# A change to a kernel

A Trainium2 kernel in raw Bass. Each change is traced through the code before it is run; then its result is given, and at the end why.

## The inputs

From the reference program:

~~~python
D_MODEL = 1024
BATCH = 1
SEQ = 512
DEPTH = 2
N_HEADS = D_MODEL // 128
HEAD_DIM = 64
ATTN_W = N_HEADS * 2 * HEAD_DIM
CONV_CH = D_MODEL
CONV_K = 31
D_FF = ((8 * D_MODEL // 3 + 255) // 256) * 256
NUM_BUCKETS = 32
MAX_DISTANCE = 128
Q_BLOCK = 128
N_BRANCH = 2
MIX_IN = 3 * ATTN_W + 2 * CONV_CH + N_BRANCH * D_MODEL
N_MOD = 9
EPS = 1e-6
kernel_name = "hybrid_diffattn_conformer_conv_macaron_adaln"
_drawn_inputs = setup_inputs
def setup_inputs(seed: int = 0) -> dict:
    key = jax.random.key(seed)
    ks = jax.random.split(key, 32)
    def nrm(k, shape, scale):
        return jax.random.normal(k, shape, jnp.float32) * scale
    def gain(k, shape):
        return 1.0 + 0.05 * jax.random.normal(k, shape, jnp.float32)
    L, D = DEPTH, D_MODEL
    return {
        "x": nrm(ks[0], (BATCH, SEQ, D), 1.0),
        "c": nrm(ks[1], (BATCH, D), 1.0),
        "ffn1_norm": gain(ks[2], (L, D)),
        "ffn1_w_in": nrm(ks[3], (L, D, 2 * D_FF), D ** -0.5),
        "ffn1_w_out": nrm(ks[4], (L, D_FF, D), D_FF ** -0.5),
        "mix_norm": gain(ks[5], (L, D)),
        "w_mix_in": nrm(ks[6], (L, D, MIX_IN), D ** -0.5),
        "lambda_q1": nrm(ks[7], (L, HEAD_DIM), 0.1),
        "lambda_k1": nrm(ks[8], (L, HEAD_DIM), 0.1),
        "lambda_q2": nrm(ks[9], (L, HEAD_DIM), 0.1),
        "lambda_k2": nrm(ks[10], (L, HEAD_DIM), 0.1),
        "subln_gain": gain(ks[11], (L, 2 * HEAD_DIM)),
        "w_attn_branch": nrm(ks[12], (L, ATTN_W, D), ATTN_W ** -0.5),
        "conv_dw": nrm(ks[13], (L, CONV_K, CONV_CH), CONV_K ** -0.5),
        "conv_dw_bias": nrm(ks[14], (L, CONV_CH), 0.02),
        "conv_ln_gain": gain(ks[15], (L, CONV_CH)),
        "conv_ln_bias": nrm(ks[16], (L, CONV_CH), 0.02),
        "w_conv_branch": nrm(ks[17], (L, CONV_CH, D), CONV_CH ** -0.5),
        "w_mix_out": nrm(ks[18], (L, D, D), D ** -0.5),
        "ffn2_norm": gain(ks[19], (L, D)),
        "ffn2_w_in": nrm(ks[20], (L, D, 2 * D_FF), D ** -0.5),
        "ffn2_w_out": nrm(ks[21], (L, D_FF, D), D_FF ** -0.5),
        "ada_w": nrm(ks[22], (L, D, N_MOD * D), 0.5 * D ** -0.5),
        "ada_b": nrm(ks[23], (L, N_MOD * D), 0.02),
        "rel_bias": nrm(ks[24], (N_HEADS, NUM_BUCKETS), 0.5),
        "final_norm": gain(ks[25], (D,)),
    }
def setup_inputs(seed=0):
    import zlib
    import numpy as np
    out = dict(_drawn_inputs(seed))
    spreads = {}
    factors = {'ffn1_norm': 5.051,
     'mix_norm': 4.316,
     'lambda_q1': 5.259,
     'lambda_k1': 59.56,
     'lambda_q2': 8.0,
     'lambda_k2': 8.0,
     'subln_gain': 6.356,
     'conv_dw_bias': 8.0,
     'conv_ln_gain': 6.245,
     'conv_ln_bias': 28.801,
     'ffn2_norm': 5.474}
    for name, (base, spread) in spreads.items():
        noise = np.random.default_rng([zlib.crc32(name.encode()), seed]).standard_normal(out[name].shape)
        drawn = base * np.exp(spread * noise) if base else spread * noise
        out[name] = __import__('jax').numpy.asarray(drawn.astype(out[name].dtype))
    for name, factor in factors.items():
        out[name] = (out[name] * factor).astype(out[name].dtype)
    return out
~~~

## The kernel

This version passes the check below. Parts that the changes do not touch are left out, as marked.

~~~python
import math
from contextlib import ExitStack
import numpy as np
import concourse.bass as bass
from concourse import mybir
from concourse.bass import ds
F32 = mybir.dt.float32
F32R = mybir.dt.float32r
ACT = mybir.ActivationFunctionType
AX = mybir.AxisListType
ALU = mybir.AluOpType
P = 128
D = 1024
TOK = 512
DEPTH = 2
HEADS = D // 128
HD = 64
CK = 31
# ... lines 19 to 24 left out
KT = D // P
FT = FF // P
QB = TOK // P
NMOD = 9
# ... lines 29 to 40 left out
    out, at = {}, 0
# ... lines 42 to 47 left out
AUXN = 3 + 2
AUX_NORM = (0, 1, AUXN - 1)
AUX_MEAN, AUX_VAR = 2, 3
RSN = 3 + 1
RS_NORM = (0, 1, RSN - 1)
RS_VAR = 2
UNITS = 3 * KT + KT
UNIT_NORM = (0, KT, UNITS - KT)
UNIT_LN = 2 * KT
ZERO_FFN1, ZERO_CONV, ZERO_LN, ZERO_MO, ZERO_FFN2, ZEROS = 1, 2, 3, 4, 5, 5
LN_MEAN, LN_VAR = 2, 4
ENTRY_SPLITS = {2: 0, 3: 1}
# ... lines 60 to 63 left out
PC_DWB, PC_LNG, PC_LNB, PC_SUB, PC_ADA = 24, 32, 40, 48, 49
PC = PC_ADA + NMOD * KT
# ... lines 66 to 81 left out
def build(nc, a, onehot, out):
    ctx = ExitStack()
    names = {}
    def sem(name):
        if name not in names:
            names[name] = ctx.enter_context(nc.semaphore(name))
        return names[name]
    place = [(nc.sbuf_base + 31) // 32 * 32]
    def at(name, shape, dt, offset=None):
        size = int(np.prod(shape[1:])) * 4
        if offset is None:
            offset = place[0]
            place[0] += (size + 31) // 32 * 32
        assert offset + size <= nc.sbuf_usable_end - 64, name
        return nc.alloc_sbuf_tensor_at(name, shape, dt, offset=offset)
    KB = 1024
    X = at("x_res", [P, KT, TOK], F32)
    h0 = place[0]
    HHI = at("h_hi", [P, KT, TOK], F32R)
    HLO = at("h_lo", [P, KT, TOK], F32R)
    r0 = place[0]
    place[0] += 96 * KB
    raw = [at(f"w_raw{s}", [P, 8, P], F32) for s in range(2)]
    whi = [at(f"w_hi{s}", [P, 8, P], F32R) for s in range(2)]
    wlo = [at(f"w_lo{s}", [P, 8, P], F32R) for s in range(2)]
    SQ = at("squares", [P, TOK], F32)
    SSUM = at("running_sum", [P, TOK], F32)
    RSTD = at("rstd", [P, TOK], F32)
    t0 = place[0]
    T = [at(f"scaled{i}", [P, TOK], F32) for i in range(2)]
# ... lines 112 to 117 left out
    ACC = at("ada_acc", [P, D], F32)
    OT = at("o_t", [P, TOK], F32)
    ACCT = at("ada_acc_turned", [P, D], F32, raw_at)
    RED = at("ada_group_sums", [P, D // 32], F32)
    SELG = at("group_select", [P, P], F32)
    BT = at("bias_tile", [P, TOK], F32)
    ident = at("ident", [P, P], F32)
    invd = at("inv_d", [P, P], F32)
    PT = at("params", [P, DEPTH * PC], F32)
    PT2 = at("params2", [P, 2 * KT], F32)
    CA = at("c_act", [P, KT], F32)
    MODC = at("modulation", [P, DEPTH * NMOD * KT], F32)
# ... lines 130 to 135 stand in the diff
    spare = at("spare", [P, 1], F32)
    eps = at("eps", [P, 1], F32)
    root_warm = at("root_warm", [P, 1], F32)
    minus_half = at("minus_half", [P, 1], F32)
    osum = at("o_square_sum", [P, QB], F32)
    ovar = at("o_variance", [P, QB], F32)
    orstd = at("o_rstd", [P, QB], F32)
# ... lines 143 to 156 left out
    GA = at("gate_a", [P, KT, TOK], F32, r0 + 48 * KB)
    MHI = at("merged_hi", [P, KT, TOK], F32R, r0 + 48 * KB)
    MLO = at("merged_lo", [P, KT, TOK], F32R, r0)
    ph = r0 + 64 * KB
    QT = at("q_t", [P, TOK], F32, ph)
    KTT = at("k_t", [P, TOK], F32, ph + 2 * KB)
    VT = at("v_t", [P, TOK], F32, ph + 4 * KB)
    V = at("v", [P, QB, P], F32, ph + 6 * KB)
    WT = at("weights_t", [P, QB, TOK], F32, ph + 8 * KB)
    GB = at("gate_b", [P, KT, TOK], F32, ph)
    CLO = at("conv_lo", [P, KT, TOK], F32R, ph + 16 * KB)
    PR = [[at(f"probs{par}_{m}", [P, (3 + par) * P], F32, ph + 16 * KB + par * 3 * KB + m * (3 + par) * 512)
           for m in range(2)] for par in range(2)]
# ... lines 170 to 175 stand in the diff
    PV = [at(f"param_rows{l}", [P, P], F32, s0 + 512 * l) for l in range(DEPTH)]
    PV2 = at("param_rows2", [P, P], F32, s0 + 1024)
    OH = at("onehot_sb", [P, TOK + P], F32, s0 + 1536)
# ... lines 179 to 182 left out
    ACC0 = at("ada_acc_first", [P, 2 * D], F32, raw_at)
    BR = at("bias_row", [P, TOK + P], F32, s0 + 12448)
    CWR = at("tap_rows", [P, DEPTH, D], F32, h0)
    YO = at("y_rows", [P, QB, D], F32, r0)
    bank = [ctx.enter_context(nc.psum_tensor(f"bank{i}", [P, TOK], F32)) for i in range(8)]
    G = bank[0:2]
    S = bank[2:4]
    TP = bank[4:6]
    O = bank[6]
    AUX = bank[7]
# ... lines 193 to 196 left out
    X2, C2, GA2, GB2 = flat(X), flat(C), flat(GA), flat(GB)
# ... lines 198 to 200 left out
    BD = nc.dram_tensor("bias_rows", [HEADS + 1, P * (TOK + P)], F32, kind="Internal")
    w_in = [a["ffn1_w_in"].rearrange("l (k p) f -> p (l k) f", p=P), a["ffn2_w_in"].rearrange("l (k p) f -> p (l k) f", p=P)]
    w_out = [a["ffn1_w_out"].rearrange("l (k p) f -> p (l k) f", p=P), a["ffn2_w_out"].rearrange("l (k p) f -> p (l k) f", p=P)]
    w_mix = a["w_mix_in"].rearrange("l (k p) f -> p (l k) f", p=P)
    w_ab = a["w_attn_branch"].rearrange("l (k p) f -> p (l k) f", p=P)
# ... lines 206 to 211 stand in the diff
    w_lo = [sem(f"w_lo_done{s}") for s in range(2)]
    w_used = [sem(f"w_used{s}") for s in range(2)]
    acc_read = [sem(f"acc_read{b}") for b in range(2)]
    @block.sync
    def _(sp):
        def slab(pair, slot, src, n=8):
            sp.wait_ge(w_lo[slot], pair)
# ... lines 219 to 234 stand in the diff
                with sp.Fori(0, FT) as i:
                    p = pair + PAIR0[f"ffn{w + 1}_in"] + i
                    slab(p, 0, cols(w_in[w], l * KT, 8, i * P))
                    slab(p, 1, cols(w_in[w], l * KT, 8, i * P + FF))
                with sp.Fori(0, KT // 2) as i:
                    for m in range(6):
                        p = pair + PAIR0[f"ffn{w + 1}_out"] + i * 3 + m // 2
# ... lines 242 to 244 left out
                with sp.Fori(0, HEADS) as h:
                    for m in range(6):
                        slab(pair + PAIR0["mix"] + h * 3 + m // 2, m % 2, cols(w_mix, l * KT, 8, h * P + m * D))
# ... lines 248 to 253 left out
        for half in range(2):
            for t in range(QB):
                sp.wait_ge(sem("y_ready"), (half + 1) * KT // 2)
                c0 = half * (D // 2)
                sp.dma_start(out[0, t * P:(t + 1) * P, c0:c0 + D // 2], YO[:, t, c0:c0 + D // 2]).then_inc(sem("y_out"), 16)
        sp.wait_ge(sem("y_out"), 16 * 2 * QB)
        for s in range(2):
            sp.wait_ge(w_raw[s], 16 * (DEPTH * PAIRS + 1))
    @block.gpsimd
    def _(pool):
        pool.memset(ident[:, :], 0.0).then_inc(sem("ident0"), 1)
        pool.memset(invd[:, :], 1.0 / D).then_inc(sem("consts"), 1)
        pool.memset(eps[:, :], EPS).then_inc(sem("consts"), 1)
        pool.memset(minus_half[:, :], -0.5).then_inc(sem("minus_half"), 1)
        pool.wait_ge(sem("ident0"), 1)
        pool.affine_select(out=ident[:, :], in_=ident[:, :], compare_op=ALU.not_equal, fill=1.0, base=0,
# ... lines 270 to 275 stand in the diff
            pool.dma_start(ADA0[:, k, 0:D], w_ada[:, k, 0:D]).then_inc(sem(f"ada0_shift{k}"), 16)
        for l in range(DEPTH):
            for n, name in enumerate(("lambda_q1", "lambda_k1", "lambda_q2", "lambda_k2")):
                pool.dma_start(LV[:, l, n, :], bass.AP(a[name].tensor, l * HD, [[0, P], [1, HD]]))\
                    .then_inc(sem("lambda_in"), 16)
        def ada_chunk(layer, m, seq):
            for k in range(KT):
                if k < 4:
                    pool.wait_ge(sem("acc_parts"), seq)
                else:
                    pool.wait_ge(sem("ada_step"), seq * KT + (k - 3))
                pool.dma_start(ada_raw[k % 4][:, :], w_ada[:, ds(layer * KT + k, 1), ds(m * D, D)].rearrange("p o f -> p (o f)"))\
# ... lines 288 to 294 stand in the diff
            with pool.Fori(0, CHUNKS_IN[0]) as g:
# ... lines 296 to 302 stand in the diff
                    .then_inc(sem("o_rstd"), 1)
            if l + 1 < DEPTH:
                with pool.Fori(0, CHUNKS_IN[1]) as g:
                    pool.wait_ge(acc_read[1], l * USES + USE0["mo"])
                    ada_chunk(l + 1, g, l * NMOD + CHUNK_SEQ["ffn2_in"] + g)
        for i in range(4):
# ... lines 309 to 314 stand in the diff
            act.activation(whi[slot][:, 0:n, :], raw[slot][:, 0:n, :], ACT.Copy).then_inc(w_hi[slot], 1)
        def root(aux, unit, scale=1.0):
            act.activation(root_warm[:, :], eps[:, :], ACT.Sqrt)
            act.wait_ge(sem("aux_ready"), aux + 1)
            act.wait_ge(sem("unit_t"), unit)
            act.activation(RSTD[:, :], AUX[:, :], ACT.Sqrt, bias=eps[:, 0:1], scale=scale).then_inc(sem("aux_read"), 1)
        def unit_split(u, b, first, hi, func, scale, bias):
            act.wait_ge(sem("unit_t"), u + 1)
            act.wait_ge(sem("unit_lo"), u if first else u - 1)
            act.activation(F[b][:, :], T[b][:, :], func, bias=bias, scale=scale).then_inc(sem("unit_f"), 1)
            act.activation(hi, T[b][:, :], func, bias=bias, scale=scale).then_inc(sem("unit_hi"), 1)
        def unit_hi(u, b, hi, bias=0.0):
# ... lines 327 to 339 stand in the diff
            act.activation(tile(HHI2, j), tile(X2, j), ACT.Copy, scale=AC[:, n % 3, ds(j, 1)]).then_inc(sem("plain_hi"), 1)
        def square_x(bank_use, t, n8, j):
            act.wait_ge(acc_read[t], bank_use + 1)
            act.wait_ge(sem("ssum_add"), n8 + j)
            act.activation(SQ[:, :], tile(X2, j), ACT.Square).then_inc(sem("sq_ready"), 1)
        act.dma_start(PV2[KT:2 * KT, :], a["c"][0, :].rearrange("(r c) -> r c", c=P)).then_inc(sem("rows2_in"), 16)
        act.dma_start(PV2[0:KT, :], a["final_norm"].rearrange("(r c) -> r c", c=P)).then_inc(sem("rows2_in"), 16)
# ... lines 347 to 384 stand in the diff
            act.dma_start(BT[:, :], src).then_inc(sem("bt_in"), 16)
        for l in range(DEPTH):
# ... lines 387 to 396 stand in the diff
                act.wait_ge(sem("first_s"), l * 2 + w + 1)
                act.activation(SHI[:, 0, :], F[0][:, :], ACT.Copy).then_inc(sem("s_hi"), 1)
                def ffn_tile(i, split=True, gate=G[0]):
# ... lines 400 to 403 left out
                    act.wait_ge(acc_read[0], u)
                    act.activation(T[0][:, :], gate[:, :], ACT.Tanh, scale=0.5).then_inc(sem("g_tanh"), 1)
                    w_hi_part(p + 1, 1)
# ... lines 407 to 412 stand in the diff
                    act.wait_ge(sem("lam_dots"), 2 * DEPTH)
                    act.wait_ge(sem("br_again"), 16)
                    act.activation(lam_exp[:, :], lam_dot[:, :], ACT.Exp).then_inc(sem("lam_exps"), 1)
# ... lines 416 to 427 left out
                def weights(i, hh):
                    act.wait_ge(sem("t_ready"), hh * 4 + (QB - i))
                    act.activation(WT[:, 0:i + 1, i * P:(i + 1) * P],
                                   TP[i % 2][:, 0:(i + 1) * P].rearrange("p (j t) -> p j t", t=P),
                                   ACT.Copy).then_inc(sem("wt_ready"), 1)
                def head_squares(hh):
# ... lines 434 to 437 left out
                    act.wait_ge(sem("o_squared"), (hh + 1) * QB)
                    act.activation(ovar[:, :], osum[:, :], ACT.Identity, bias=eps[:, 0:1], scale=1.0 / P).then_inc(sem("o_var"), 1)
                def head_scale(hh):
                    act.wait_ge(sem("o_rstd"), hh + 1)
                    for t in range(QB):
                        act.activation(OT[:, t * P:(t + 1) * P], O[:, t * P:(t + 1) * P], ACT.Copy,
                                       scale=orstd[:, t:t + 1]).then_inc(sem("o_scaled"), 1)
                def head_hi(hh, hi):
                    act.wait_ge(sem("o_turned"), hh + 1)
                    act.activation(hi, AUX[:, :], ACT.Copy, scale=subg[:, ds(l, 1)]).then_inc(sem("ao_hi"), 1)
                def mix(h, first):
# ... lines 449 to 451 left out
                    def exps(i):
                        par, si, n = i % 2, hh * 4 + (QB - 1 - i), (i + 1) * P
                        for m in range(2):
                            act.wait_ge(sem("max_done"), si * 2 + (m + 1))
                            act.activation(PR[par][m][:, 0:n], PR[par][m][:, 0:n], ACT.Exp, bias=nmx[:, par, m:m + 1],
                                           scale=-1.0, accum_out=rsum[:, par, m:m + 1]).then_inc(sem("exp_done"), 1)
                    def first_map(i):
                        par, si, n = i % 2, hh * 4 + (QB - 1 - i), (i + 1) * P
                        act.wait_ge(sem("inv_ready"), si + 1)
                        act.activation(PR[par][0][:, 0:n], PR[par][0][:, 0:n], ACT.Copy,
                                       scale=rinv[:, par, 0:1]).then_inc(sem("first_scaled"), 1)
                    if first:
# ... lines 464 to 466 left out
                        act.activation(KTT[:, :], SQ[:, :], ACT.Identity, bias=wshift[:, 1:2]).then_inc(sem("first_qk"), 1)
                    else:
                        weights(1, hh - 1)
                        w_hi_part(p + 1, 0)
                        act.activation(QT[:, :], G[0][:, :], ACT.Copy, scale=-HD ** -0.5).then_inc(acc_read[0], 1)
# ... lines 472 to 474 left out
                        act.activation(KTT[:, :], G[1][:, :], ACT.Copy).then_inc(acc_read[1], 1)
                        head_scale(hh - 1)
                    w_hi_part(p + 2, 0)
                    act.activation(VT[:, :], G[0][:, :], ACT.Copy).then_inc(acc_read[0], 1)
# ... lines 479 to 483 left out
                    act.activation(T[1][:, :], G[1][:, :], ACT.Copy, scale=0.5).then_inc(acc_read[1], 1)
                    act.wait_ge(sem("vtp_ready"), hh + 1)
                    act.activation(V[:, :, :].rearrange("p j e -> p (j e)"), TP[0][:, :], ACT.Copy).then_inc(sem("v_ready"), 1)
# ... lines 487 to 492 left out
                    act.activation(F[1][:, :], G[0][:, :], ACT.Tanh, scale=0.5).then_inc(acc_read[0], 1)
# ... lines 494 to 499 left out
                    act.activation(tile(GA2, h), G[1][:, :], ACT.Tanh, scale=0.5).then_inc(acc_read[1], 1)
# ... lines 501 to 512 left out
                for j in range(KT):
# ... lines 514 to 517 left out
                    if j < KT // 2:
                        act.activation(GB[:, 2 * j, :], G[0][:, :], ACT.Tanh, scale=0.5).then_inc(acc_read[0], 1)
# ... lines 520 to 528 left out
                    if j < KT // 2:
                        act.activation(GB[:, 2 * j + 1, :], G[1][:, :], ACT.Tanh, scale=0.5).then_inc(acc_read[1], 1)
                    if j == 0:
                        head_scale(l * HEADS + HEADS - 1)
                    if j == LN_MEAN:
                        act.wait_ge(sem("aux_ready"), l * AUXN + AUX_MEAN + 1)
                        act.activation(F[1][:, :], AUX[:, :], ACT.Copy).then_inc(sem("aux_read"), 1)
                    conv_norm(j, 1)
                with act.Fori(0, KT // 2) as i:
                    for t in range(2):
                        w_hi_part(l * PAIRS + PAIR0["brb"] + i + 1, t)
                        act.wait_ge(sem("merged"), l * KT + i * 2 + (t + 1))
                        act.activation(tile(MHI2, i * 2 + t), F[t][:, :], ACT.Copy).then_inc(sem("m_hi"), 1)
# ... lines 542 to 546 left out
        root(DEPTH * AUXN, DEPTH * UNITS)
        for j in range(KT):
            act.wait_ge(sem("yt_ready"), j + 1)
            act.activation(YO[:, :, j * P:(j + 1) * P], TP[j % 2][:, :].rearrange("p (t c) -> p t c", c=P), ACT.Copy)\
                .then_inc(sem("y_ready"), 1)
        act.wait_ge(sem("bt_in"), 16 * (DEPTH * HEADS + 1))
    @block.vector
    def _(dve):
        def w_lo_part(pair, slot, n=8):
# ... lines 556 to 561 stand in the diff
            dve.wait_ge(sem("ssum_clear"), count)
# ... lines 563 to 569 stand in the diff
        def unit_gain(u, b, first, src, gain):
            dve.wait_ge(sem("unit_lo"), u if first else u - 1)
            dve.scalar_tensor_tensor(out=T[b][:, :], in0=src, scalar=gain, in1=RSTD[:, :],
                                     op0=ALU.mult, op1=ALU.mult).then_inc(sem("unit_t"), 1)
        def unit_lo(u, b, lo, hi, shift=None):
            dve.wait_ge(sem("unit_hi"), u + 1)
            if shift is None:
                ins = dve.tensor_tensor(lo, T[b][:, :], hi.bitcast(F32), ALU.subtract)
            else:
                ins = dve.scalar_tensor_tensor(out=lo, in0=T[b][:, :], scalar=shift, in1=hi.bitcast(F32),
                                               op0=ALU.add, op1=ALU.subtract)
            ins.then_inc(sem("unit_lo"), 1)
# ... lines 582 to 610 stand in the diff
            low(5)
            scaled(7)
            low(6)
            low(7)
            for t in range(2):
                dve.tensor_scalar(wshift[:, t:t + 1], S[t][:, 0:1], S[t][:, 1:2], rows[t], ALU.add, ALU.mult)\
                    .then_inc(sem("shift_read"), 1)
        def shift_columns(l, k):
            n = l * 3 + k
            sh = MODC[:, l * (NMOD * KT) + 3 * k * KT:l * (NMOD * KT) + (3 * k + 1) * KT]
            dve.tensor_copy(SHP[:, k, :, 0], sh).then_inc(sem("shift_parts"), 1)
            dve.wait_ge(sem("shift_parts"), 2 * n + 1)
            dve.tensor_tensor(SHP[:, k, :, 1], sh, SHP[:, k, :, 0].bitcast(F32), ALU.subtract).then_inc(sem("shift_parts"), 1)
        def plain_lo(n, j):
            dve.wait_ge(sem("plain_hi"), n * KT + j + 1)
            dve.scalar_tensor_tensor(out=tile(HLO2, j), in0=tile(X2, j), scalar=AC[:, n % 3, ds(j, 1)],
                                     in1=tile(HHI2, j).bitcast(F32), op0=ALU.mult, op1=ALU.subtract).then_inc(sem("plain_lo"), 1)
        def update_x(pair, slot, bank_use, t, k, j):
            dve.wait_ge(w_used[slot], pair + 1)
            dve.scalar_tensor_tensor(out=tile(X2, j), in0=G[t][:, :], scalar=GC[:, k, ds(j, 1)], in1=tile(X2, j),
                                     op0=ALU.mult, op1=ALU.add).then_inc(acc_read[t], 1)
        def add_square(n8, j):
            dve.wait_ge(sem("sq_ready"), n8 + j + 1)
            dve.wait_ge(sem("ssum_add"), n8 + j)
            dve.tensor_tensor(SSUM[:, :], SSUM[:, :], SQ[:, :], ALU.add).then_inc(sem("ssum_add"), 1)
# ... lines 636 to 653 left out
        def first_parts(part, n):
            dve.wait_ge(sem("ada0_step"), (n + 1) * KT)
            dve.transpose(ACC[:, :], ACC0[:, part * D:(part + 1) * D]).then_inc(sem("first_turned"), 1)
# ... lines 657 to 666 left out
        def chunk_columns(layer, hc, turn):
# ... lines 668 to 672 left out
            ins.then_inc(sem("modc_ready"), 1)
# ... lines 674 to 691 left out
        dve.tensor_scalar(TB[0:BUCKETS, :], TP[0][0:BUCKETS, 0:HEADS], -1.0, None, ALU.mult).then_inc(sem("tb_rows"), 1)
        dve.wait_ge(sem("tb_rows"), 2)
        dve.tensor_copy(TBX[0:BUCKETS + 1, :, :], TB[0:BUCKETS + 1, :].unsqueeze(2).to_broadcast([BUCKETS + 1, HEADS, P // HEADS]))\
            .then_inc(sem("tbx_ready"), 1)
        def first_step(part, name, k):
            acc, cut = ACC0[:, part * D:(part + 1) * D], slice(part * D, (part + 1) * D)
            dve.wait_ge(sem(f"ada0_{name}{k}"), 16)
            if k == 0:
                dve.tensor_scalar(acc, ADA0[:, 0, cut], CA[:, 0:1], None, ALU.mult).then_inc(sem("ada0_step"), 1)
                return
            dve.wait_ge(sem("ada0_step"), (1 - part) * KT + k)
            dve.scalar_tensor_tensor(out=acc, in0=ADA0[:, k, cut], scalar=CA[:, k:k + 1], in1=acc,
# ... lines 704 to 727 stand in the diff
        shift_columns(0, 0)
        for l in range(DEPTH):
            for w in range(2):
# ... lines 731 to 750 left out
                dve.tensor_tensor(SLO[:, 0, :], F[0][:, :], SHI[:, 0, :].bitcast(F32), ALU.subtract).then_inc(sem("s_lo"), 1)
                def ffn_tile(i, seq=0, steps=(), split=True, banks=G):
# ... lines 753 to 766 left out
                    dve.tensor_tensor(F[0][:, :], banks[1][:, :], T[1][:, :], ALU.mult).then_inc(acc_read[1], 1)
# ... lines 768 to 797 left out
                if w and chunks:
                    dve.wait_ge(sem("modc_ready"), (l + 1) * NMOD + 1)
# ... lines 800 to 803 left out
                    dve.wait_ge(sem("modc_ready"), l * NMOD + CHUNKS_IN[0] + 1)
# ... lines 805 to 834 left out
                dve.wait_ge(sem("modc_ready"), l * NMOD + CHUNKS_IN[0] + CHUNKS_OUT + 1)
# ... lines 836 to 865 left out
                    dve.wait_ge(sem("ssum_clear"), l * ZEROS + 1 + ZERO_CONV)
# ... lines 867 to 872 left out
                def mix(h, first):
# ... lines 874 to 953 left out
                for j in range(KT):
                    p = l * PAIRS + PAIR0["gb"] + j
                    for t in range(2):
# ... lines 957 to 968 left out
                        if (j, t) == (LN_MEAN, 1):
                            dve.wait_ge(sem("aux_read"), l * AUXN + AUX_MEAN + 1)
# ... lines 971 to 1023 left out
        for j in range(KT):
            dve.wait_ge(sem("unit_lo"), DEPTH * UNITS)
# ... lines 1026 to 1030 left out
    def _(pe):
        def slab(pair, slot, acc, hi, lo, k0=0, n=8, first=True, last=True, ready=None, at=()):
            pe.wait_ge(w_hi[slot], pair + 1)
            pe.wait_ge(w_lo[slot], pair + 1)
            for k in range(n):
                if ready:
                    ready(k0 + k)
                if k in at:
                    at[k]()
                wh, wl = whi[slot][:, k, :], wlo[slot][:, k, :]
                pe.matmul(acc, wh, hi[:, k0 + k, :], start=first and k == 0, stop=False)
# ... lines 1042 to 1048 stand in the diff
                    at[k]()
                for slot, n in ((1, k - lag), (0, k)):
                    if not 0 <= n < KT:
                        continue
                    if n == 0:
                        pe.wait_ge(w_hi[slot], pair + 1)
                        pe.wait_ge(w_lo[slot], pair + 1)
                        if banks is G:
# ... lines 1057 to 1063 stand in the diff
                        pe.matmul(S[slot][:, 0:2], wh, SHP[:, shift, n, :], start=n == 0, stop=False)
                        pe.matmul(S[slot][:, 0:2], wl, SHP[:, shift, n, :], start=False, stop=n == KT - 1)
                    mm = pe.matmul(acc, wl, HHI[:, n, :], start=False, stop=n == KT - 1)
                    if n == KT - 1:
                        if not late:
                            mm.then_inc(w_used[slot], 1)
                    elif shift is not None and slot == 1:
                        mm.then_inc(sem("plain_read"), 1)
            if late:
                pe.wait_ge(sem("scale0_ready"), 1)
                first_sum(1).then_inc(sem("mod_summed"), 1)
                pe.wait_ge(sem("shift_parts"), 2)
                for slot in range(2):
                    for n in range(KT):
                        wh, wl = whi[slot][:, n, :], wlo[slot][:, n, :]
                        pe.matmul(S[slot][:, 0:2], wh, SHP[:, shift, n, :], start=n == 0, stop=False)
                        mm = pe.matmul(S[slot][:, 0:2], wl, SHP[:, shift, n, :], start=False, stop=n == KT - 1)
                    mm.then_inc(w_used[slot], 1)
        def entry(l, k, name):
            n = l * 3 + k
            pair, use = l * PAIRS + PAIR0[name], l * USES + USE0[name]
# ... lines 1085 to 1093 stand in the diff
        def norm_mean(aux, n8):
            pe.wait_ge(sem("row_sums"), QB)
            pe.wait_ge(sem("ssum_add"), n8)
            mean(aux, SSUM[:, :])
        def first_sum(n):
            pe.wait_ge(sem("first_parts"), n + 1)
            return pe.matmul(O[:, 0:D // 32], SELG[:, :], RED[:, :], start=True, stop=True)
        def mod_sum_parts(turn):
            pe.wait_ge(sem("acc_parts"), turn)
            pe.wait_ge(sem("modc_ready"), turn)
            pe.matmul(O[:, 0:D // 32], SELG[:, :], RED[:, :], start=True, stop=True).then_inc(sem("mod_summed"), 1)
        pe.wait_ge(sem("consts"), 3)
        pe.wait_ge(sem("rows2_in"), 32)
        pe.transpose(O[:, 0:2 * KT], PV2[0:2 * KT, :], ident[0:2 * KT, 0:2 * KT]).then_inc(sem("ptp_ready"), 1)
        pe.wait_ge(sem("table_in"), 32)
        pe.transpose(TP[0][0:BUCKETS, 0:HEADS], TBR[0:HEADS, :], ident[0:HEADS, 0:HEADS]).then_inc(sem("tbp_ready"), 1)
        pe.wait_ge(sem("tbx_ready"), 1)
# ... lines 1111 to 1133 stand in the diff
        pe.wait_ge(sem("pt_ready"), 1 + DEPTH)
        pe.wait_ge(sem("cw_ready"), DEPTH)
        for l in range(DEPTH):
            pe.wait_ge(sem("o_scaled"), l * HEADS * QB)
            for w in range(2):
                n_in, n_out = f"ffn{w + 1}_in", f"ffn{w + 1}_out"
                def ffn_tile(i, reads=0):
# ... lines 1141 to 1143 left out
                    slab(p, 0, G[0][:, :], HHI, HLO)
# ... lines 1145 to 1171 left out
                def turn_weights(i, hh):
# ... lines 1173 to 1178 left out
                    for j in range(i + 1):
                        mm = pe.transpose(TP[i % 2][:, j * P:(j + 1) * P], PR[i % 2][0][:, j * P:(j + 1) * P], ident[:, :])
                    mm.then_inc(sem("t_ready"), 1)
                def values(hh):
                    pe.wait_ge(sem("wt_ready"), hh * 4 + 4)
                    pe.wait_ge(sem("o_scaled"), hh * QB)
                    for t in range(QB):
                        for j in range(t + 1):
                            mm = pe.matmul(O[:, t * P:(t + 1) * P], WT[:, j, t * P:(t + 1) * P], V[:, j, :],
                                           start=(j == 0), stop=(j == t))
                    mm.then_inc(sem("o_ready"), 1)
                def turn_output(hh):
                    pe.wait_ge(sem("o_scaled"), (hh + 1) * QB)
                    pe.wait_ge(sem("ao_lo"), hh)
                    for t in range(QB):
                        mm = pe.transpose(AUX[:, t * P:(t + 1) * P], OT[:, t * P:(t + 1) * P], ident[:, :])
                    mm.then_inc(sem("o_turned"), 1)
                def mix(h, first):
# ... lines 1197 to 1199 left out
                    def scores(i):
                        si, n = hh * 4 + (QB - 1 - i), (i + 1) * P
                        pe.wait_ge(sem("max_done"), si * 2)
                        for m in range(2):
                            mm = pe.matmul(S[m][:, 0:n], QT[m * HD:(m + 1) * HD, i * P:(i + 1) * P],
                                           KTT[m * HD:(m + 1) * HD, 0:n], start=True, stop=True)
                        mm.then_inc(sem("s_ready"), 1)
                    def turn_v():
                        pe.wait_ge(acc_read[0], b + 2)
                        pe.wait_ge(sem("wt_ready"), hh * 4)
                        for j in range(QB):
                            mm = pe.transpose(TP[0][:, j * P:(j + 1) * P], VT[:, j * P:(j + 1) * P], ident[:, :])
# ... lines 1212 to 1264 left out
                with pe.Fori(0, KT // 2) as i:
                    for t in range(2):
                        pe.wait_ge(acc_read[t], l * USES + USE0["brb"] + i)
                        slab(l * PAIRS + PAIR0["brb"] + i, t, G[t][:, :], CHI, CLO,
                             ready=lambda k: pe.wait_ge(sem("unit_lo"), l * UNITS + UNIT_LN + k + 1))
                with pe.Fori(0, KT // 2) as i:
                    for t in range(2):
                        pe.wait_ge(acc_read[t], l * USES + USE0["mo"] + i)
                        slab(l * PAIRS + PAIR0["mo"] + i, t, G[t][:, :], MHI, MLO,
                             ready=lambda k: pe.wait_ge(sem("m_lo"), l * KT + k + 1))
        norm_mean(DEPTH * AUXN, DEPTH * 3 * KT)
        for j in range(KT):
# ... lines 1277 to 1279 left out
            for t in range(QB):
                mm = pe.transpose(TP[j % 2][:, t * P:(t + 1) * P], T[j % 2][:, t * P:(t + 1) * P], ident[:, :])
# ... lines 1282 to 1303 left out
~~~

## The check

Each version is built for the chip and then run in the instruction-level simulator with its race detector on. The run must end, and the outputs must be finite and agree with the reference within bounds. A version can fail by a data race, a semaphore race, a deadlock, NaN or inf, wrong values, a read of memory that it has not written, or a refusal by the build. The simulator fills memory that was never written with NaN and refuses most reads of bytes that still belong to an earlier tile.

## Change 1, to the kernel above

~~~diff
--- before.py
+++ after.py
@@ -130,6 +130,8 @@
     AC = at("norm_scale", [P, 3, KT], F32)
     GC = at("gates", [P, 3, KT], F32)
     row_sq = at("row_squares", [P, QB], F32)
+    row_var = at("row_variance", [P, QB], F32)
+    row_rstd = at("row_rstd", [P, QB], F32)
     SHP = at("shift_parts", [P, 3, KT, 2], F32R)
     wshift = at("w_shift", [P, 2], F32)
     CW = at("conv_taps", [P, DEPTH * HEADS, CK], F32)
@@ -170,6 +172,8 @@
     z0 = ph + 23 * KB
     Z = at("glu", [P, TOK + 32], F32, z0)
     CAB = [at(f"conv_part{i}", [P, TOK], F32, z0 + 2176 + 2 * KB * i) for i in range(2)]
+    whi_next = [at(f"w_hi_next{s}", [P, 8, P], F32R, r0 + 64 * KB + s * 4 * KB) for s in range(2)]
+    wlo_next = [at(f"w_lo_next{s}", [P, 8, P], F32R, r0 + 72 * KB + s * 4 * KB) for s in range(2)]
     ADA0 = at("ada_first", [P, KT, 2 * D], F32, r0)
     XS = at("x_rows", [P, QB, D], F32, r0 + 64 * KB)
     s0 = r0 + 80 * KB
@@ -206,6 +210,13 @@
     w_cb = a["w_conv_branch"].rearrange("l (k p) f -> p (l k) f", p=P)
     w_mo = a["w_mix_out"].rearrange("l (k p) f -> p (l k) f", p=P)
     w_ada = a["ada_w"].rearrange("l (k p) f -> p (l k) f", p=P)
+    def param_rows(l):
+        r = 0
+        for name, n in (("ffn1_norm", KT), ("mix_norm", KT), ("ffn2_norm", KT), ("conv_dw_bias", KT),
+                        ("conv_ln_gain", KT), ("conv_ln_bias", KT), ("subln_gain", 1), ("ada_b", NMOD * KT)):
+            yield r, n, a[name][l, :].rearrange("(r c) -> r c", c=P)
+            r += n
+        assert r == PC
     block = ctx.enter_context(nc.Block())
     w_raw = [sem(f"w_raw_in{s}") for s in range(2)]
     w_hi = [sem(f"w_hi_done{s}") for s in range(2)]
@@ -219,16 +230,10 @@
             sp.dma_start(raw[slot][:, 0:n, :], src).then_inc(w_raw[slot], 16)
         def cols(w, k0, n, c0):
             return w[:, ds(k0, n), ds(c0, P)]
-        for l in range(DEPTH):
-            rows = [("ffn1_norm", KT), ("mix_norm", KT), ("ffn2_norm", KT), ("conv_dw_bias", KT),
-                    ("conv_ln_gain", KT), ("conv_ln_bias", KT), ("subln_gain", 1), ("ada_b", NMOD * KT)]
-            r = 0
-            for name, n in rows:
-                sp.dma_start(PV[l][r:r + n, :], a[name][l, :].rearrange("(r c) -> r c", c=P)).then_inc(sem("rows_in"), 16)
-                r += n
-            assert r == PC
         for t in range(QB):
             sp.dma_start(XS[:, t, :], a["x"][0, t * P:(t + 1) * P, :]).then_inc(sem(f"x_in{t}"), 16)
+        for r, n, src in param_rows(0):
+            sp.dma_start(PV[0][r:r + n, :], src).then_inc(sem("rows_in"), 16)
         for l in range(DEPTH):
             pair = l * PAIRS
             for w in range(2):
@@ -270,6 +275,10 @@
                            pattern=[[-1, P]], channel_multiplier=1).then_inc(sem("consts"), 1)
         for k in range(KT):
             pool.dma_start(ADA0[:, k, D:2 * D], w_ada[:, k, D:2 * D]).then_inc(sem(f"ada0_scale{k}"), 16)
+        pool.wait_ge(sem("minus_half"), 1)
+        pool.wait_ge(sem("row_var"), 1)
+        pool.tensor_tensor(row_rstd[:, :], row_var[:, :], minus_half[:, :].to_broadcast([P, QB]), ALU.pow)\
+            .then_inc(sem("row_rstd"), 1)
         for s in range(2):
             pool.wait_ge(w_raw[s], 16)
         for k in range(KT):
@@ -288,7 +297,11 @@
                     .then_inc(sem(f"ada_in{k % 4}"), 16)
         pool.wait_ge(sem("ada0_step"), 2 * KT)
         pool.wait_ge(sem("lam_dots"), 2 * DEPTH)
-        pool.wait_ge(sem("br_ready"), 1)
+        pool.wait_ge(sem("br_copied"), 2)
+        for c in range(HEADS):
+            src = BD[0, :]
+            pool.dma_start(bass.AP(src.tensor, src.offset + c * (P // HEADS) * (TOK + P),
+                                   [[P * (TOK + P), HEADS], [TOK + P, P // HEADS], [1, TOK + P]]), BR[:, :]).then_inc(sem("br_out"), 16)
         pool.wait_ge(sem("br_out"), 16 * HEADS)
         pool.wait_ge(sem("mod_summed"), 1)
         for l in range(DEPTH):
@@ -296,7 +309,6 @@
                 ada_chunk(l, g + 2, l * NMOD + g)
             with pool.Fori(0, CHUNKS_OUT) as g:
                 ada_chunk(l, g + (2 + CHUNKS_IN[0]), l * NMOD + CHUNK_SEQ["ffn1_out"] + g)
-            pool.wait_ge(sem("minus_half"), 1)
             with pool.Fori(0, HEADS) as h:
                 pool.wait_ge(sem("o_var"), l * HEADS + 1 + h)
                 pool.tensor_tensor(orstd[:, :], ovar[:, :], minus_half[:, :].to_broadcast([P, QB]), ALU.pow)\
@@ -309,6 +321,9 @@
             pool.wait_ge(sem(f"ada_in{i}"), (DEPTH * NMOD - CHUNKS_IN[1]) * (KT // 4) * 16)
     @block.scalar
     def _(act):
+        def w_hi_next(slot):
+            act.wait_ge(w_raw[slot], 2 * 16)
+            act.activation(whi_next[slot][:, :, :], raw[slot][:, :, :], ACT.Copy).then_inc(w_hi[slot], 1)
         def w_hi_part(pair, slot, n=8):
             act.wait_ge(w_raw[slot], (pair + 1) * 16)
             act.wait_ge(w_used[slot], pair)
@@ -327,13 +342,15 @@
             act.wait_ge(sem("unit_t"), u + 1)
             act.activation(hi, T[b][:, :], ACT.Identity, bias=bias).then_inc(sem("unit_hi"), 1)
         def norm_units(l, k, pair):
-            root(l * AUXN + AUX_NORM[k], l * UNITS + UNIT_NORM[k])
+            first = l == 0 and k == 0
+            if not first:
+                root(l * AUXN + AUX_NORM[k], l * UNITS + UNIT_NORM[k])
             for j in range(KT):
                 if j < KT - 1:
                     act.wait_ge(sem("plain_read"), (l * 3 + k) * (KT - 1) + j + 1)
                 unit_hi(l * UNITS + UNIT_NORM[k] + j, j % 2, HHI[:, j, :],
                         MODC[:, ds(l * (NMOD * KT) + 3 * k * KT + j, 1)])
-                if j in ENTRY_SPLITS:
+                if j in ENTRY_SPLITS and not first:
                     w_hi_part(pair + 1, ENTRY_SPLITS[j])
         def plain_hi(n, j):
             act.wait_ge(sem("ac_ready"), n + 1)
@@ -347,38 +364,44 @@
         act.dma_start(TBR[0:HEADS, :], a["rel_bias"]).then_inc(sem("table_in"), 16)
         act.dma_start(OH[0:BUCKETS + 1, :], onehot).then_inc(sem("table_in"), 16)
         for l in range(DEPTH):
-            act.dma_start(CWR[0:CK, l, :], a["conv_dw"][l, :, :]).then_inc(sem("taps_in"), 16)
+            for r0_, r1_ in ((0, 16), (16, CK)):
+                act.dma_start(CWR[r0_:r1_, l, :], a["conv_dw"][l, r0_:r1_, :]).then_inc(sem("taps_in"), 16)
         act.wait_ge(sem("pt_ready"), 1)
         act.activation(CA[:, :], PT2[:, KT:2 * KT], ACT.Silu).then_inc(sem("ca_ready"), 1)
+        for r, n, src in param_rows(1):
+            act.dma_start(PV[1][r:r + n, :], src).then_inc(sem("rows_in"), 16)
         act.wait_ge(sem("consts"), 3)
         act.wait_ge(sem("br_ready"), 1)
         act.activation(BR[:, 0:TOK], TP[1][:, :], ACT.Copy).then_inc(sem("br_copied"), 1)
         act.activation(BR[:, TOK:TOK + P], TP[0][:, 0:P], ACT.Copy).then_inc(sem("br_copied"), 1)
-        for j in range(KT):
-            act.wait_ge(sem("xp_ready"), j + 1)
-            act.activation(X[:, j, :], bank[2 + j % 2][:, :], ACT.Copy).then_inc(sem("x_ready"), 1)
+        for n in range(2 * QB):
+            t, half = n // 2, n % 2
+            act.wait_ge(sem("xp_ready"), n + 1)
+            act.activation(X[:, half * 4:half * 4 + 4, t * P:(t + 1) * P],
+                           bank[2 + half][:, :].rearrange("p (j t) -> p j t", t=P), ACT.Copy).then_inc(sem("x_ready"), 1)
         for t in range(QB):
             if t >= 2:
                 act.wait_ge(sem("rows_squared"), t - 1)
             act.activation(JUNK[t % 2][:, :], XS[:, t, :], ACT.Square, accum_out=row_sq[:, t:t + 1]).then_inc(sem("rows_squared"), 1)
+        act.wait_ge(sem("rows_squared"), QB)
+        act.activation(row_var[:, :], row_sq[:, :], ACT.Identity, bias=eps[:, 0:1], scale=1.0 / D).then_inc(sem("row_var"), 1)
         act.wait_ge(sem("tapsp_ready"), DEPTH)
         for l in range(DEPTH):
             act.activation(CW2[:, l * HEADS * CK:(l + 1) * HEADS * CK], G[l][:, 0:HEADS * CK], ACT.Copy)\
                 .then_inc(sem("cw_ready"), 1)
+        act.wait_ge(sem("ssum_clear"), 1)
+        act.wait_ge(sem("row_rstd"), 1)
+        for t in range(QB):
+            act.activation(SSUM[:, t * P:(t + 1) * P], ident[:, :], ACT.Copy, scale=row_rstd[:, t:t + 1]).then_inc(sem("row_sums"), 1)
         for s in range(2):
             w_hi_part(0, s)
-        act.wait_ge(sem("ssum_clear"), 1)
-        for t in range(QB):
-            act.wait_ge(sem("rows_squared"), t + 1)
-            act.activation(SSUM[:, t * P:(t + 1) * P], ident[:, :], ACT.Copy, scale=row_sq[:, t:t + 1]).then_inc(sem("row_sums"), 1)
+        act.wait_ge(sem("aux_ready"), 1)
+        act.activation(RSTD[:, :], AUX[:, :], ACT.Copy, scale=float(D)).then_inc(sem("aux_read"), 1)
         act.wait_ge(sem("cw_ready"), DEPTH)
         for j in range(KT):
             plain_hi(0, j)
-        act.wait_ge(sem("br_copied"), 2)
-        for c in range(HEADS):
-            src = BD[0, :]
-            act.dma_start(bass.AP(src.tensor, src.offset + c * (P // HEADS) * (TOK + P),
-                                  [[P * (TOK + P), HEADS], [TOK + P, P // HEADS], [1, TOK + P]]), BR[:, :]).then_inc(sem("br_out"), 16)
+        for s in range(2):
+            w_hi_next(s)
         def load_bias_tile(h):
             src = BD[ds(h, 1), :]
             src = bass.AP(src.tensor, src.offset + (P - 1), [[TOK + P - 1, P], [1, TOK]])
@@ -387,10 +410,6 @@
             for w in range(2):
                 n_in, n_out = f"ffn{w + 1}_in", f"ffn{w + 1}_out"
                 norm_units(l, 2 * w, l * PAIRS + PAIR0[n_in])
-                if l == 0 and w == 0:
-                    act.wait_ge(sem("br_out"), 16 * HEADS)
-                    act.dma_start(BD[HEADS, :].rearrange("(p x) -> p x", p=P), BD[0, :].rearrange("(p x) -> p x", p=P))                        .then_inc(sem("br_again"), 16)
-                    load_bias_tile(0)
                 act.wait_ge(sem("first_gate"), l * 2 + w + 1)
                 act.activation(T[0][:, :], F[1][:, :], ACT.Tanh, scale=0.5).then_inc(sem("g_tanh"), 1)
                 w_hi_part(l * PAIRS + PAIR0[n_in] + 2, 0)
@@ -407,6 +426,11 @@
                     act.wait_ge(acc_read[1], u + 1)
                     act.activation(tile(SHI2, i), F[0][:, :], ACT.Copy).then_inc(sem("s_hi"), 1)
                 ffn_tile(1, False, TP[0])
+                if l == 0 and w == 0:
+                    act.wait_ge(sem("br_out"), 16 * HEADS)
+                    act.dma_start(BD[HEADS, :].rearrange("(p x) -> p x", p=P), BD[0, :].rearrange("(p x) -> p x", p=P))\
+                        .then_inc(sem("br_again"), 16)
+                    load_bias_tile(0)
                 with act.Fori(2, FT) as i:
                     ffn_tile(i)
                 if l == 0 and w == 0:
@@ -556,6 +580,10 @@
             dve.wait_ge(w_hi[slot], pair + 1)
             dve.tensor_tensor(wlo[slot][:, 0:n, :], raw[slot][:, 0:n, :], whi[slot][:, 0:n, :].bitcast(F32),
                               ALU.subtract).then_inc(w_lo[slot], 1)
+        def w_lo_next(slot):
+            dve.wait_ge(w_hi[slot], 2)
+            dve.tensor_tensor(wlo_next[slot][:, :, :], raw[slot][:, :, :], whi_next[slot][:, :, :].bitcast(F32),
+                              ALU.subtract).then_inc(w_lo[slot], 1)
         def clear_sum():
             dve.memset(SSUM[:, :], 0.0).then_inc(sem("ssum_clear"), 1)
         def sum_cleared(count):
@@ -563,7 +591,7 @@
         def reciprocal(aux, r):
             dve.wait_ge(sem("aux_read"), aux + 1)
             dve.reciprocal(RSTD[:, :], RSTD[:, :]).then_inc(sem("rstd_ready"), 1)
-            dve.wait_ge(sem("rstd_ready"), r + 1)
+            dve.wait_ge(sem("rstd_ready"), r)
         def unit_scale(u, b, first, src):
             dve.wait_ge(sem("unit_hi"), u if first else u - 1)
             dve.tensor_tensor(T[b][:, :], src, RSTD[:, :], ALU.mult).then_inc(sem("unit_t"), 1)
@@ -582,29 +610,47 @@
         def unit_rest(u, b, lo, hi):
             dve.wait_ge(sem("unit_hi"), u + 1)
             dve.tensor_tensor(lo, F[b][:, :], hi.bitcast(F32), ALU.subtract).then_inc(sem("unit_lo"), 1)
+        def norm_scaled(l, k, j):
+            unit_gain(l * UNITS + UNIT_NORM[k] + j, j % 2, j == 0, X[:, j, :], AC[:, k, j:j + 1])
+        def norm_begin(l, k):
+            if l == 0 and k == 0:
+                dve.wait_ge(sem("aux_read"), 1)
+            else:
+                reciprocal(l * AUXN + AUX_NORM[k], l * RSN + RS_NORM[k])
+            norm_scaled(l, k, 0)
+            norm_scaled(l, k, 1)
         def norm_units(l, k, pair, rows):
-            reciprocal(l * AUXN + AUX_NORM[k], l * RSN + RS_NORM[k])
+            first = l == 0 and k == 0
             u = l * UNITS + UNIT_NORM[k]
             def scaled(j):
-                unit_gain(u + j, j % 2, j == 0, X[:, j, :], AC[:, k, j:j + 1])
+                norm_scaled(l, k, j)
             def low(j):
                 unit_lo(u + j, j % 2, HLO[:, j, :], HHI[:, j, :], MODC[:, ds(l * (NMOD * KT) + (3 * k * KT + j), 1)])
             def read_bank(t):
                 dve.wait_ge(w_used[t], pair + 1)
                 dve.tensor_tensor((F[1], SQ)[t][:, :], G[t][:, :], RSTD[:, :], ALU.mult).then_inc(acc_read[t], 1)
-            scaled(0)
-            scaled(1)
+            if not first:
+                norm_begin(l, k)
             low(0)
+            if first:
+                w_lo_next(0)
             scaled(2)
             low(1)
             scaled(3)
             low(2)
-            read_bank(0)
-            w_lo_part(pair + 1, 0)
-            low(3)
-            read_bank(1)
-            scaled(4)
-            w_lo_part(pair + 1, 1)
+            if first:
+                w_lo_next(1)
+                scaled(4)
+                low(3)
+                read_bank(0)
+                read_bank(1)
+            else:
+                read_bank(0)
+                w_lo_part(pair + 1, 0)
+                low(3)
+                read_bank(1)
+                scaled(4)
+                w_lo_part(pair + 1, 1)
             scaled(5)
             low(4)
             scaled(6)
@@ -704,24 +750,28 @@
                                      op0=ALU.mult, op1=ALU.add).then_inc(sem("ada0_step"), 1)
         dve.wait_ge(sem("ca_ready"), 1)
         for k in range(KT):
+            if k == KT - 1:
+                w_lo_part(0, 0)
             first_step(1, "scale", k)
         first_parts(1, 0)
         for l in range(DEPTH):
             dve.wait_ge(sem("ptp_ready"), l + 2)
             dve.tensor_copy(PT[:, l * PC:(l + 1) * PC], TP[l][:, 0:PC]).then_inc(sem("pt_ready"), 1)
-        w_lo_part(0, 0)
-        w_lo_part(0, 1)
         dve.wait_ge(sem("pt_ready"), 1 + DEPTH)
         dve.wait_ge(sem("scale0_summed"), 1)
         quarter_columns(KT).then_inc(sem("scale0_ready"), 1)
         dve.wait_ge(sem("scale0_ready"), 1)
         scale_columns(0, 0).then_inc(sem("ac_ready"), 1)
         dve.wait_ge(sem("ac_ready"), 1)
-        for j in range(KT):
+        plain_lo(0, 0)
+        plain_lo(0, 1)
+        w_lo_part(0, 1)
+        for j in range(2, KT):
             plain_lo(0, j)
         for k in range(KT):
             first_step(0, "shift", k)
         first_parts(0, 1)
+        norm_begin(0, 0)
         dve.wait_ge(sem("mod_summed"), 1)
         quarter_columns(0).then_inc(sem("modc_ready"), 1)
         dve.wait_ge(sem("modc_ready"), 1)
@@ -1042,7 +1092,7 @@
                 pe.matmul(acc, wh, lo[:, k0 + k, :], start=False, stop=False)
                 mm = pe.matmul(acc, wl, hi[:, k0 + k, :], start=False, stop=last and k == n - 1)
             mm.then_inc(w_used[slot], 1)
-        def two_slabs(pair, use, ready, shift=None, at={}, banks=G, late=False):
+        def two_slabs(pair, use, ready, shift=None, at={}, banks=G, late=False, weights=(whi, wlo)):
             lag = 4
             for k in range(KT + lag):
                 if k in at:
@@ -1057,7 +1107,7 @@
                             pe.wait_ge(acc_read[slot], use)
                     if slot == 0:
                         ready(n)
-                    wh, wl, acc = whi[slot][:, n, :], wlo[slot][:, n, :], banks[slot][:, :]
+                    wh, wl, acc = weights[0][slot][:, n, :], weights[1][slot][:, n, :], banks[slot][:, :]
                     pe.matmul(acc, wh, HHI[:, n, :], start=n == 0, stop=False)
                     pe.matmul(acc, wh, HLO[:, n, :], start=False, stop=False)
                     if shift is not None and not late:
@@ -1085,9 +1135,9 @@
             if n:
                 pe.wait_ge(sem("shift_parts"), 2 * (n + 1))
             two_slabs(pair, use, lambda j: pe.wait_ge(sem("plain_lo"), n * KT + j + 1), k,
-                      {3 if n else 8: lambda: norm_mean(l * AUXN + AUX_NORM[k], n * KT)}, late=n == 0)
+                      {3: lambda: norm_mean(l * AUXN + AUX_NORM[k], n * KT)} if n else {}, late=n == 0)
             two_slabs(pair + 1, use + 1, lambda j: pe.wait_ge(sem("unit_lo"), l * UNITS + UNIT_NORM[k] + j + 1),
-                      banks=G if name == "mix" else TP)
+                      banks=G if name == "mix" else TP, weights=(whi, wlo) if n else (whi_next, wlo_next))
         def mean(aux, src):
             pe.wait_ge(sem("aux_read"), aux)
             pe.matmul(AUX[:, :], invd[:, :], src, start=True, stop=True).then_inc(sem("aux_ready"), 1)
@@ -1111,23 +1161,25 @@
         wide = TBX[0:BUCKETS + 1, :, :].rearrange("b h c -> b (h c)")
         pe.matmul(TP[1][:, :], wide, OH[0:BUCKETS + 1, 0:TOK], start=True, stop=True)
         pe.matmul(TP[0][:, 0:P], wide, OH[0:BUCKETS + 1, TOK:TOK + P], start=True, stop=True).then_inc(sem("br_ready"), 1)
-        for j in range(KT):
-            if j >= 2:
-                pe.wait_ge(sem("x_ready"), j - 1)
-            for t in range(QB):
-                if j == 0:
-                    pe.wait_ge(sem(f"x_in{t}"), 16)
-                mm = pe.transpose(bank[2 + j % 2][:, t * P:(t + 1) * P], XS[:, t, j * P:(j + 1) * P], ident[:, :])
+        for n in range(2 * QB):
+            t, half = n // 2, n % 2
+            if n >= 2:
+                pe.wait_ge(sem("x_ready"), n - 1)
+            pe.wait_ge(sem(f"x_in{t}"), 16)
+            for j in range(4):
+                mm = pe.transpose(bank[2 + half][:, j * P:(j + 1) * P], XS[:, t, (half * 4 + j) * P:(half * 4 + j + 1) * P],
+                                  ident[:, :])
             mm.then_inc(sem("xp_ready"), 1)
         pe.wait_ge(sem("rows_in"), 16 * 8 * DEPTH)
         pe.wait_ge(sem("br_copied"), 2)
         for l in range(DEPTH):
             pe.transpose(TP[l][:, 0:PC], PV[l][0:PC, :], ident[0:PC, 0:PC]).then_inc(sem("ptp_ready"), 1)
-        pe.wait_ge(sem("taps_in"), 16 * DEPTH)
+        pe.wait_ge(sem("taps_in"), 16 * 2 * DEPTH)
         for l in range(DEPTH):
             for h in range(HEADS):
                 mm = pe.transpose(G[l][:, h * CK:(h + 1) * CK], CWR[0:CK, l, h * P:(h + 1) * P], ident[0:CK, 0:CK])
             mm.then_inc(sem("tapsp_ready"), 1)
+        norm_mean(0, 0)
         pe.wait_ge(sem("pt_ready"), 1)
         pe.wait_ge(sem("selg"), 1)
         first_sum(0).then_inc(sem("scale0_summed"), 1)
~~~

### Trace

1. Hunks in order.
 - SBUF: adds `row_var` and `row_rstd` [P, 4]. Adds `whi_next`/`wlo_next` at r0+64K to r0+80K, over `XS`.
 - `param_rows(l)`; SP now loads x, then layer 0's rows. ACT loads layer 1's rows.
 - Pool: `row_rstd` by pow. It takes over the eight BR to BD DMAs (`br_out`) and drops its later `minus_half` wait.
 - ACT: `w_hi_next`; the first `norm_units` skips `root` and the entry splits; tap DMAs are cut in two; X copies go by (t, half); `row_var`; `SSUM` scaled by `row_rstd`; `RSTD` copied from `AUX`; the BD copy and bias tile move after `ffn_tile(1)`.
 - DVE: `w_lo_next`; `rstd_ready` wait r instead of r+1; `norm_begin`; slab and `plain_lo` order; `norm_begin(0, 0)` ahead of `mod_summed`.
 - PE: `weights=` argument, new x transposes, `taps_in` 64, early `norm_mean(0, 0)`.

2. X transposes. n=0 fills bank 2 and n=1 bank 3. n=2 refills bank 2 after `x_ready` 1, and n=7 refills bank 3 after 6. Each copy writes `X[:, half*4:half*4+4, t*P:...]` as [128,4,128] from a [128,4,128] view. Both counters end at 8, which equals KT.

3. Row and tap counts. `rows_in` receives 8 increments of 16 from SP and 8 from ACT, and PE waits for 256, their sum. ACT issues layer 1's rows after `pt_ready` 1, which needs only the earlier PT2 transpose. Taps: two DMAs per layer give 64 in all, as waited.

4. Statistics. `row_var` waits `rows_squared` 4. Pool's pow waits `minus_half` and `row_var`, with SBUF operands only. ACT writes `ident*row_rstd[:, t]` to `SSUM` after `ssum_clear` and `row_rstd`. PE averages with `invd` after `row_sums` 4, giving rstd/D on every partition. ACT multiplies by D into `RSTD`, and DVE waits `aux_read` 1. The algebra closes.
 Does Pool blocking on `row_var` strand anyone? Before it, ACT needs XS, `xp_ready`, `pt_ready` 1, `consts` 3 and `br_ready`, none from later Pool work in the printed lines.

5. `rstd_ready`. The first norm no longer increments it. Layer 0 k=1 has r=1 and is now the first reciprocal, so waiting for 1 is its own completion. The final one has r=8 and is the eighth increment if the left-out variance use goes through the same helper; that call is not printed.

6. `whi_next` over `XS`. ACT writes it after seeing `xp_ready` 8 (PE's last XS read) and `rows_squared` 4 (its own). DVE writes `wlo_next` after `w_hi` 2, behind the same waits. PE reads after `w_hi` 2 and `w_lo` 2. `raw[slot]` gets pair 1 after `w_lo` 1; ACT waits 32. Pair 2 returns to `whi` after `w_used` 2. The overlay holds on these lines.

7. DVE's early `w_lo_part(0, 0)` waits `w_hi[0]` 1. ACT reaches that after `tapsp_ready`, `ssum_clear`, `row_rstd`. PE's tap transposes precede its `pt_ready` wait, so no cycle appears. The first `clear_sum` call is in left-out lines.

8. `br_out` now follows Pool's `lam_dots` wait, and ACT waits for it before tiles 2 onward. DVE's `lam_dots` lines are left out. Pool already gated the ada chunks on them, so DVE must produce them before its first chunk step; the printed lines show no cycle.

9. `norm_begin(0, 0)` now comes directly after `first_parts(0, 1)`. It performs `norm_scaled` for j=0 and 1, each ending `.then_inc(sem("unit_t"), 1)`. Only afterwards does DVE run `dve.wait_ge(sem("mod_summed"), 1)` and `quarter_columns(0).then_inc(sem("modc_ready"), 1)`. What else consumes `unit_t`?
 ACT's first `norm_units` calls `unit_hi` with bias `MODC[:, ds(l * (NMOD * KT) + 3 * k * KT + j, 1)]`, that is MODC columns 0 and 1. `unit_hi` waits only `unit_t` u+1.

10. Were MODC columns 0..7 written by then? `quarter_columns(KT)` precedes `scale_columns(0, 0)`, and `quarter_columns(0)` precedes `shift_columns(0, 0)`, which reads columns 0..7. So the shift columns come from the later call. Formerly the first `unit_t` increment was in DVE's `norm_units`, after the `modc_ready` wait, and thereby covered the bias. That order has gone for units 0 and 1.

11. Could `plain_read` restore it? ACT waits `plain_read` 1 for j=0 and 2 for j=1. In `two_slabs`, slot 1 with n<7 executes `mm.then_inc(sem("plain_read"), 1)` whether or not `late`. n=0 comes at k=4, n=1 at k=5. The `late` block, whose `first_sum(1).then_inc(sem("mod_summed"), 1)` feeds `quarter_columns(0)`, lies after the whole k loop. So `plain_read` 1 and 2 precede `mod_summed` on PE and imply nothing about MODC columns 0..7.

12. Other ACT waits before it? The last ones are `aux_ready` 1, `cw_ready`, `ac_ready`, `w_raw` 32. `w_raw` 32 follows DVE's `w_lo_part(0, 1)`, which precedes the shift steps. None is behind `modc_ready`, and the skipped `root` waited on nothing of it either.

13. First trips. DVE finishes `norm_scaled(0)`: `unit_t`=1. ACT with `plain_read`≥1 may start `unit_hi` j=0, reading MODC column 0, while DVE runs `norm_scaled(1)` or waits for `mod_summed`. DVE then writes column 0. Read and write of the same bytes have no order. Unit 2 is safe: `scaled(2)` comes after `modc_ready` in DVE's order. DVE's own `low(0)` is also after it.

14. Consequence. When ACT arrives early the column has never been written, so NaN goes into HHI; if it arrives late the values are right. Either way no semaphore orders the pair.

15. Forecast: steps 9 to 13 give an unordered ACT read against a DVE write of MODC columns 0 and 1, present on every schedule. The NaN of an unwritten read is its likely symptom but depends on timing, so the race ranks first. The remaining new accesses closed or rest on unprinted lines.

Verdict before the run: it fails with a data race (chance of passing: 5 in 100).

### Result

The version read memory that it had not written, or went out of bounds.

~~~text
RuntimeError: Attempt to read data for sbuf tensor modulation_82 (id: 39) accessed memory that's partially uninitialized
~~~

## Trying a fix

Steps 9 to 13 found it: `modulation_82` is `MODC`, whose columns 0 and 1 are the `unit_hi` biases. The message names neither column nor engine. ACT must get its own `modc_ready` wait; this keeps the early `norm_begin(0, 0)`.

~~~diff
--- before.py
+++ after.py
@@ -346,4 +346,6 @@
             if not first:
                 root(l * AUXN + AUX_NORM[k], l * UNITS + UNIT_NORM[k])
+            else:
+                act.wait_ge(sem("modc_ready"), 1)
             for j in range(KT):
                 if j < KT - 1:
~~~

The first `modc_ready` increment is on `quarter_columns(0)`, which writes the columns, so ACT reads after it. DVE waits for 1 itself, so printed later increments follow. `mod_summed` needs PE's plain pass and `first_parts`, neither behind ACT's `norm_units`; no cycle appears. `whi_next` over left-out tiles and the moved bias-tile loads could still hide a second fault, a moderate risk. Chance of passing: 77 in 100.

The patched version passed the check.

The pass confirms that `modc_ready` 1 covers both bias columns without a deadlock, and that neither risk named for left-out tiles or the bias-tile loads showed; it tests no hunk alone, and the patched version was not run on a chip. The body of `quarter_columns` is left out; that it writes columns 0 to 7 is read from `shift_columns(0, 0)`, which uses them right after it, and the pass agrees. The patch cures the fault. It gives up only the start of `unit_hi` ahead of the shift columns. Putting `norm_begin(0, 0)` back after DVE's own `modc_ready` wait would mend it too, but would give up the early start of `norm_scaled` for units 0 and 1.

## Why change 1 failed

The deciding rule comes from the code: a bias column needs a path from its write to the read, through a semaphore of its own or through one that another operand shares. DVE's `dve.wait_ge(sem("modc_ready"), 1)` used to stand before its first `unit_t` increment and carried that path. The Trainium skill's big-picture page says engines synchronize only through semaphores, so on a chip `unit_hi` could read a stale shift; that was not run.

The trace in hindsight. Steps 9 to 13 reached the cause. The fault in the reasoning is step 15, which ranked the race first because it is "present on every schedule" and treated the unwritten read as its likely symptom. The pair is unordered on every schedule, but which failure is reported first depends on which access runs first, and an early read meets unwritten bytes before the writes of the pair are complete.

The printed order shows that the read is likely early. After `unit_t` 1, DVE still runs a full [P, TOK] `norm_scaled`, waits for `mod_summed`, and only then writes. ACT's earlier work ends with `w_hi_next`, which needs `raw` loads released by `w_lo_part(0, 0)` and `w_lo_part(0, 1)`, both ahead of DVE's remaining `plain_lo` and eight shift steps. The `plain_read` 1 that ACT waits for next needs DVE's `plain_lo` only up to the fourth. ACT may thus be waiting on `unit_t` already, though the message's "partially" suggests that part of the column was written by the time of the read. Step 13 left the timing open without this comparison.

Step 14 also erred: it let NaN flow into `HHI`, although the check lists a read of unwritten memory as a failure of its own, and the message shows the read refused.

To carry over. When a producer's increments move ahead of a wait or a write in its queue, list every operand the consumer reads after that semaphore, biases included, and find for each a path from its write to the read. If the operand has never been written before, compare what remains before the write with what remains before the read to judge whether an unwritten read or a race is likelier to be reported first.
